# A change to a kernel

A Trainium2 kernel in raw Bass for eight cores. Each change is traced through the code before it is run; then its result is given, and at the end why.

## The inputs

From the reference program:

~~~python
D_MODEL = 1024
BATCH = 2
SEQ = 8192
DEPTH = 1
MLA_HEADS = 8
MLA_Q_LORA = 256
MLA_KV_LORA = 128
MLA_NOPE_DIM = 64
MLA_ROPE_DIM = 32
MLA_V_DIM = 64
FOX_HEADS = 8
FOX_HEAD_DIM = 64
D_FF = 4 * D_MODEL
Q_BLOCK = 128
ROPE_THETA = 10000.0
NORM_EPS = 1e-6
MAX_POS_OFFSET = 1024
FORGET_BIAS_LO = 1.0
FORGET_BIAS_HI = 6.0
IN_SPLITS = (MLA_Q_LORA, MLA_KV_LORA, MLA_ROPE_DIM,
             FOX_HEADS * FOX_HEAD_DIM, FOX_HEADS * FOX_HEAD_DIM, FOX_HEADS * FOX_HEAD_DIM,
             FOX_HEADS, D_MODEL, D_MODEL)
D_IN = sum(IN_SPLITS)
FORGET_COL_START = sum(IN_SPLITS[:6])
kernel_name = "hybrid_mla_fox_gated_block"
def setup_inputs(seed: int = 0) -> dict:
    key = jax.random.key(seed)
    ks = jax.random.split(key, 20)
    L = DEPTH
    def w(k, shape, fan_in):
        return jax.random.normal(k, shape, jnp.float32) * fan_in ** -0.5
    def gain(k, shape):
        return 1.0 + 0.05 * jax.random.normal(k, shape, jnp.float32)
    x = jax.random.normal(ks[0], (BATCH, SEQ, D_MODEL), jnp.float32)
    offset = jax.random.randint(ks[1], (BATCH, 1), 0, MAX_POS_OFFSET, dtype=jnp.int32)
    positions = (offset + jnp.arange(SEQ, dtype=jnp.int32)[None, :]).astype(jnp.int32)
    b_in = 0.02 * jax.random.normal(ks[2], (L, D_IN), jnp.float32)
    forget_bias = jnp.linspace(FORGET_BIAS_LO, FORGET_BIAS_HI, FOX_HEADS, dtype=jnp.float32)
    b_in = b_in.at[:, FORGET_COL_START:FORGET_COL_START + FOX_HEADS].add(forget_bias)
    return {
        "x": x,
        "positions": positions,
        "ln_pre_mix": gain(ks[3], (L, D_MODEL)),
        "ln_post_mix": gain(ks[4], (L, D_MODEL)),
        "ln_pre_mlp": gain(ks[5], (L, D_MODEL)),
        "ln_post_mlp": gain(ks[6], (L, D_MODEL)),
        "w_in": w(ks[7], (L, D_MODEL, D_IN), D_MODEL),
        "b_in": b_in,
        "q_a_norm": gain(ks[8], (L, MLA_Q_LORA)),
        "w_uq": w(ks[9], (L, MLA_Q_LORA, MLA_HEADS * (MLA_NOPE_DIM + MLA_ROPE_DIM)), MLA_Q_LORA),
        "kv_a_norm": gain(ks[10], (L, MLA_KV_LORA)),
        "w_uk": w(ks[11], (L, MLA_KV_LORA, MLA_HEADS * MLA_NOPE_DIM), MLA_KV_LORA),
        "w_uv": w(ks[12], (L, MLA_KV_LORA, MLA_HEADS * MLA_V_DIM), MLA_KV_LORA),
        "w_o_mla": w(ks[13], (L, MLA_HEADS * MLA_V_DIM, D_MODEL), MLA_HEADS * MLA_V_DIM),
        "w_o_fox": w(ks[14], (L, FOX_HEADS * FOX_HEAD_DIM, D_MODEL), FOX_HEADS * FOX_HEAD_DIM),
        "w_out": w(ks[15], (L, D_MODEL, D_MODEL), D_MODEL),
        "w_ff1": w(ks[16], (L, D_MODEL, D_FF), D_MODEL),
        "w_ff2": w(ks[17], (L, D_FF, D_MODEL), D_FF),
    }
~~~

## The kernel

This version passes the check below. Parts that the changes do not touch are left out, as marked.

~~~python
import contextlib
import types
import numpy as np
import ml_dtypes
import concourse.bass as bass
import concourse.mybir as mybir
from concourse.bass_utils import run_bass_kernel_spmd
F32 = mybir.dt.float32
BF16 = mybir.dt.bfloat16
I32 = mybir.dt.int32
AF = mybir.ActivationFunctionType
ALU = mybir.AluOpType
S = 8192
D = 1024
# ... lines 15 to 23 stand in the diff
    __slots__ = ("writers", "readers", "gen_deps")
    def __init__(self, after=()):
        self.writers = list(after)
        self.readers = []
        self.gen_deps = list(after)
def _snap(f):
# ... lines 30 to 32 left out
    for c in f.__closure__:
        try:
            cells.append(types.CellType(c.cell_contents))
        except ValueError:
# ... lines 37 to 58 stand in the diff
        self.dma = dma
        self.cost = 0.0
# ... lines 61 to 66 stand in the diff
        self.dsem = None
        self.dval = 0
        self.dprev = None
class Prog:
    ENGS = ("pe", "act", "dve", "pool", "sp")
    NRING = 12
# ... lines 73 to 76 left out
        self.seg = 0
    def _add(self, eng, fn, reads, writes, dma, cow=(), track=True, n=None):
        i = Ins(eng, _snap(fn), dma)
        i.idx = len(self.ins)
        i.cost = _cost(eng, dma, n)
        i.seg = self.seg
        i.nosig = not track
        deps = {}
# ... lines 85 to 87 left out
        for t in writes:
            g = list(t.writers) + list(t.readers)
            for w in g:
                deps[w.idx] = w
            t.gen_deps = g
# ... lines 93 to 98 stand in the diff
            t.writers = [i]
            t.readers = []
        for t in cow:
            t.writers.append(i)
        deps.pop(i.idx, None)
# ... lines 104 to 109 stand in the diff
        return i
    def op(self, eng, fn, reads=(), writes=(), cow=(), track=True, n=None):
        return self._add(eng, fn, reads, writes, False, cow, track, n)
    def dma(self, q, fn, reads=(), writes=(), cow=()):
        return self._add(q, fn, reads, writes, True, cow)
    def reschedule(self, segs):
# ... lines 116 to 119 left out
        for sg in sorted(by_seg):
            lst = by_seg[sg]
            if sg in segs:
                lst = self._list_schedule(lst)
            new.extend(lst)
        self.ins = new
# ... lines 126 to 204 stand in the diff
                lasts[i.eng] = i
        dmas = [i for i in order if i.dma]
# ... lines 207 to 211 left out
    def barrier(self):
        lasts = [v for v in self.last.values() if v is not None]
        dmas = list(self.dmas_since_barrier)
# ... lines 215 to 223 left out
    def emit(self, sems):
# ... lines 225 to 237 left out
        for i in self.ins:
            if i.dma:
# ... lines 240 to 242 left out
                i.dsem = sems["ring"][i.eng][slot]
# ... lines 244 to 249 left out
        def run_engine(engname, eng):
            waited = {}
            for i in per_eng[engname]:
# ... lines 253 to 256 left out
                for d in deps:
                    if d.dma:
                        s, v = d.dsem, d.dval
                    else:
                        if d.eng == engname and not i.dma and engname == "pe":
                            continue
                        s, v = sems["cnt"][d.eng], d.signo
# ... lines 264 to 266 left out
                for key, (s, v) in need.items():
                    if waited.get(key, 0) >= v:
                        continue
                    eng.wait_ge(s, v)
                    waited[key] = v
# ... lines 272 to 274 left out
                if i.dma:
                    r.then_inc(i.dsem, 16)
# ... lines 277 to 279 left out
class Ring:
    def __init__(self, n):
        self.n = n
        self.toks = [Tok() for _ in range(n)]
        self.i = -1
    def next(self):
        self.i += 1
        k = self.i % self.n
        return k, self.toks[k]
def build_program(dbg=False):
    nc = bass.Bass("TRN2", target_bir_lowering=False)
    P = Prog()
    def din(name, shape, dt=F32):
        return nc.dram_tensor(name, list(shape), dt, kind="ExternalInput")
    def dscr(name, shape, dt):
        return nc.dram_tensor(name, list(shape), dt, kind="Internal")
    xb_h = din("xb", [S, D])
    xo_h = din("xo", [NOWN, D])
    posb_h = din("posb", [128, 64], I32)
    poso_h = din("poso", [128, 16], I32)
    sel_h = din("selT", [128, 32], BF16)
    mask_h = din("maskT", [128, 64], BF16)
    ropec_h = din("ropec", [128, 64])
# ... lines 303 to 310 left out
    w_fk_h = din("w_fk", [4, 128, 1024])
    w_fv_h = din("w_fv", [128, 8 * 512])
    w_fq_h = din("w_fq", [4, 128, 1024])
    w_cq_h = din("w_cq", [128, 8 * 256])
    w_g_h = din("w_g", [2048, 1024])
    w_uq_h = din("w_uq", [128, 2 * 768])
    w_uk_h = din("w_uk", [128, 512])
    w_uv_h = din("w_uv", [128, 512])
    w_om_h = din("w_o_mla", [128, 4 * D])
    w_of_h = din("w_o_fox", [128, 4 * D])
    w_out_h = din("w_out", [128, 8 * D])
    w_ff1_h = din("w_ff1", [128, 8 * DFF])
    w_ff2_h = din("w_ff2", [128, 32 * D])
    out_h = nc.dram_tensor("out", [NOWN, D], F32, kind="ExternalOutput")
    KTf = dscr("KTf", [512, S], BF16).ap()
    KFX = dscr("KFX", [48, S], BF16)
# ... lines 327 to 331 left out
    QFX = dscr("QFX", [48, NOWN], BF16)
    QTm = dscr("QTm", [8, 96, NOWN], BF16).ap()
    SG = dscr("SG", [2, 8, 128, NOWN], BF16).ap()
    OT = dscr("OT", [2, 512, NOWN], F32).ap()
    DEN = dscr("DEN", [4, 16, 512], F32)
# ... lines 337 to 345 stand in the diff
    t_Kf, t_Kx, t_Km, t_KR, t_Vf, t_Vm, t_Qf, t_Qx, t_Qm, t_SG, t_OT, t_DEN = [tok4() for _ in range(12)]
    xb, xo = xb_h.ap(), xo_h.ap()
# ... lines 348 to 356 left out
    with contextlib.ExitStack() as es0:
        sb0 = mk_alloc(es0)
        sems = {"cnt": {}, "ring": {}}
        for e in Prog.ENGS:
            sems["cnt"][e] = es0.enter_context(nc.semaphore("c_" + e))
            sems["ring"][e] = [es0.enter_context(nc.semaphore(f"r_{e}{k}")) for k in range(Prog.NRING)]
        ident = sb0("ident", [128, 128], BF16)
# ... lines 364 to 371 stand in the diff
            gt = sbx(name, [128, len(idxs), D], F32)
            tk = Tok(after)
            for k, gi in enumerate(idxs):
# ... lines 375 to 382 left out
        P.op("dve", lambda e: e.memset(cst[:, 1:2], 1.0), [t_cst], [t_cst])
        def rstd_from_ss(ss_ap, n_feat, reads, rs_out, tok_out):
# ... lines 385 to 391 stand in the diff
                act_acc[0] += act_share[0]
                eng = "act" if act_acc[0] >= 1.0 else "dve"
# ... lines 394 to 402 left out
        def normA(x_ap, x_tok, g_ap, g_tok, xn_t, ring):
            st, st_tok = new_stat()
# ... lines 405 to 433 left out
        NKV = 3
        NQ = 3
        KT = sbX("KT", [96, NKV, 2048], BF16)
        VV = sbX("VV", [128, NKV, 1040], BF16)
        QQ = sbX("QQ", [96, NQ, 512], BF16)
        k_toks = [Tok() for _ in range(NKV)]
# ... lines 440 to 546 left out
        def x_steps(j):
            out = []
            for u in range(16):
                groups = slot_groups(j)
                for gi, grp in enumerate(groups):
                    cols = sum(b[2] for bank in grp for b in bank)
                    def step(u=u, grp=grp, gi=gi, n=len(groups)):
                        qk_exp(j, u, grp, gi == 0, gi == n - 1)
                        if len(infl) > LAG:
                            pv()
                    out.append((2 * cols / 2.4, step))
            return out
# ... lines 559 to 561 left out
        def merge(xs, ys, delay=0.0, end=0.97, after_y=None):
# ... lines 563 to 580 left out
        sbY = mk_alloc(esY)
        XS = 4
        xt = sbY("xt", [128, XS, D], F32)
        xt_ring = Ring(XS)
        xn = sbY("xn", [128, 3, D], BF16)
        xn_ring = Ring(3)
        hT = sbY("hT", [128, 2, 8, 512], BF16)
        hT_toks = [[Tok() for _ in range(4)] for _ in range(2)]
# ... lines 589 to 607 stand in the diff
            normB(xn, xk, xtok, hT[:, p % 2, :, t * 128:(t + 1) * 128], hT_toks[p % 2][t])
        def wtile(name, shape):
            return sbY(name, shape, BF16), Tok()
        def wload(dst, src, tk):
            P.dma("pool", lambda e: e.dma_start(out=dst, in_=src), [], [], [tk])
        wC, t_wC = wtile("wC", [128, 8, 168])
        wfk, _ = wtile("wfk", [128, 4, 8, 128])
        t_wfk = [Tok() for _ in range(4)]
        wfv, t_wfv = wtile("wfv", [128, 8, 512])
        wuk, t_wuk = wtile("wuk", [128, 512])
        wuv, t_wuv = wtile("wuv", [128, 512])
        wfq, _ = wtile("wfq", [128, 4, 8, 128])
# ... lines 620 to 639 stand in the diff
        g_kv = sbY("g_kv", [128, 1], F32)
# ... lines 641 to 650 left out
        for _, h_, off, C_ in col_specs:
            P.dma("sp", lambda e: e.dma_start(out=rowt[r_:r_ + C_, :], in_=bass.AP(h_, off, [[128, C_], [1, 128]])), [], [], [t_rowt])
            colv.append((r_, C_))
            r_ += C_
# ... lines 655 to 662 stand in the diff
        b_fk, b_fq, b_g, g_kv, g_q = [colb[:, a:a + n_] for a, n_ in colv]
# ... lines 664 to 668 left out
        P.op("pool", lambda e: e.affine_select(out=triU[:], in_=onesm[:], pattern=[[1, 128]], compare_op=ALU.is_ge,
# ... lines 670 to 681 stand in the diff
        vmst = sbY("vmst", [128, 8, 260], BF16)
# ... lines 683 to 707 left out
        kfst = sbY("kfst", [24, 2, 512], BF16)
# ... lines 709 to 743 stand in the diff
            ta = eg_ring.toks[0]
            a3 = ang.rearrange("p (n f) -> p n f", n=16)
            posb3 = bass.AP(posf, n0, [[80, 128], [1, 16], [0, 32]])
            invb3 = bass.AP(rc, 0, [[64, 128], [0, 16], [1, 32]])
            shb3 = bass.AP(rc, 32, [[64, 128], [0, 16], [1, 32]])
            P.op("dve", lambda e: e.tensor_tensor(out=a3, in0=posb3, in1=invb3, op=ALU.mult), [t_pos, t_posf], [ta])
            P.op("dve", lambda e: e.tensor_tensor(out=a3, in0=a3, in1=shb3, op=ALU.add), [ta], [ta])
            P.op("dve", lambda e: e.tensor_scalar(out=tq, in0=ang, scalar1=float(1.0 / (2 * PI)), scalar2=None, op0=ALU.mult), [ta], [ta])
            P.op("dve", lambda e: e.tensor_copy(out=ki, in_=tq), [ta], [t_qtmp])
            P.op("dve", lambda e: e.tensor_copy(out=tq, in_=ki), [t_qtmp], [ta])
            P.op("dve", lambda e: e.scalar_tensor_tensor(out=ang, in0=tq, scalar=float(-2 * PI), in1=ang, op0=ALU.mult, op1=ALU.add), [ta], [ta])
            P.op("dve", lambda e: e.tensor_scalar(out=ang, in0=ang, scalar1=-PI, scalar2=PI, op0=ALU.max, op1=ALU.min), [ta], [ta])
            P.op("act", lambda e: e.activation(out=dst, in_=a3, func=AF.Sin), [ta], [tok_dst])
# ... lines 757 to 763 left out
        def chunk_slots(p):
# ... lines 765 to 871 left out
            def uvproj(t):
                yp, _, ytk = ynext()
                P.op("pe", lambda e: e.matmul(yp, lhsT=ckvT[:, t * 128:(t + 1) * 128], rhs=wuv[:], start=True, stop=True), [t_ckvT, t_wuv], [ytk])
                dst = bass.AP(vmst, t * 65, [[8 * 260, 128], [260, 8], [1, 64]])
# ... lines 876 to 878 left out
            K_, V_, U_, C_ = 1.75, 1.75, 0.25, 0.65
            s0 = [(C_, lambda t=t: ckr_mm(t)) for t in range(4)] + [(0.0, ckn_norm), (0.0, f_log), (0.0, rope_k), (K_, lambda: kproj(0))]
            s1 = [(K_, lambda: kproj(1)), (K_, lambda: kproj(2)), (0.3, ckn_T), (K_, lambda: kproj(3)), (0.4, f_cum)]
# ... lines 882 to 896 stand in the diff
            cols = slice(k * 512, (k + 1) * 512)
            hTr = hT_toks[hs]
            def qfox(m):
                yp, _, ytk = ynext()
                for fc in range(8):
                    P.op("pe", lambda e: e.matmul(yp, lhsT=wfq[:, m, fc, :], rhs=hT[:, hs, fc, :], start=(fc == 0), stop=(fc == 7)), hTr + [t_wfq[m]], [ytk])
                sk, stok = kst_ring.next()
                evac_bias(kst[:, sk, :], yp, b_fq[:, m:m + 1], [ytk, t_colb], [stok])
                P.dma("sp", lambda e: e.dma_start(out=QTf[m * 128:(m + 1) * 128, cols], in_=kst[:, sk, :]), [stok], [], [t_Qf[k]])
            def cq_mm(t):
                yp, _, ytk = ynext()
                for fc in range(8):
                    P.op("pe", lambda e: e.matmul(yp[:, 0:256], lhsT=hT[:, hs, fc, t * 128:(t + 1) * 128], rhs=wcq[:, fc, :],
                                                  start=(fc == 0), stop=(fc == 7)), [hTr[t], t_wcq], [ytk], n=256)
                ck, ctok = cq_ring.next()
                P.op("dve", lambda e: e.tensor_tensor(out=cq[:, ck, :], in0=yp[:, 0:256], in1=b_cq[:], op=ALU.add), [ytk, t_bcq], [ctok], n=256)
                st, st_tok = new_stat()
                P.op("act", lambda e: e.activation(out=cqn[:, t, :], in_=cq[:, ck, :], func=AF.Square, accum_out=st[:, 0:1]), [ctok], [st_tok, cqn_toks[t]], n=256)
                rstd_from_ss(st[:, 0:1], 256, [st_tok], st[:, 2:4], st_tok)
                P.op("dve", lambda e: e.tensor_scalar(out=cqn[:, t, :], in0=cq[:, ck, :], scalar1=st[:, 2:3], scalar2=None, op0=ALU.mult),
                     [ctok, st_tok], [cqn_toks[t]], n=256)
            def cq_T(half):
                _, pb, ytk = ynext()
                for tt in range(2):
                    t = half * 2 + tt
                    for lc in range(2):
                        P.op("pe", lambda e: e.transpose(out=pb[:, (lc * 2 + tt) * 128:(lc * 2 + tt + 1) * 128], in_=cqn[:, t, lc * 128:(lc + 1) * 128], identity=ident[:]),
                             [cqn_toks[t], t_ident], [ytk], n=128)
                for lc in range(2):
                    fst = half == 0 and lc == 0
                    P.op("dve", lambda e: e.tensor_scalar(out=cqT[:, lc, half * 256:(half + 1) * 256], in0=pb[:, lc * 256:(lc + 1) * 256], scalar1=g_q[:, lc:lc + 1],
                                                         scalar2=None, op0=ALU.mult), [ytk, t_colb], ([t_cqT] if fst else []), ([] if fst else [t_cqT]), n=256)
            def qfull(t):
                n = 4 * k + t
                for hf in range(2):
                    yp, _, ytk = ynext()
                    for lc in range(2):
# ... lines 934 to 942 stand in the diff
                rr = [t_qf, t_cso]
                P.op("dve", lambda e: e.tensor_tensor(out=qtmp[:, 0], in0=x1, in1=co, op=ALU.mult), rr, [t_qtmp], n=128)
                P.op("dve", lambda e: e.tensor_tensor(out=qtmp[:, 1], in0=x2, in1=sn, op=ALU.mult), rr, [], [t_qtmp], n=128)
                P.op("dve", lambda e: e.tensor_tensor(out=qtmp[:, 2], in0=x2, in1=co, op=ALU.mult), rr, [], [t_qtmp], n=128)
                P.op("dve", lambda e: e.tensor_tensor(out=qtmp[:, 3], in0=x1, in1=sn, op=ALU.mult), rr, [], [t_qtmp], n=128)
                P.op("dve", lambda e: e.tensor_tensor(out=qb3[:, :, 64:80], in0=qtmp[:, 0], in1=qtmp[:, 1], op=ALU.subtract), [t_qtmp], [btok], n=128)
                P.op("dve", lambda e: e.tensor_tensor(out=qb3[:, :, 80:96], in0=qtmp[:, 2], in1=qtmp[:, 3], op=ALU.add), [t_qtmp], [], [btok], n=128)
                P.op("pool", lambda e: e.tensor_copy(out=qb3[:, :, 0:64], in_=q3[:, :, 0:64]), [t_qf], [], [btok])
# ... lines 951 to 958 stand in the diff
            eg_cur = [None]
# ... lines 960 to 971 stand in the diff
                P.op("dve", lambda e: e.tensor_scalar(out=eg[:, ek, hf * 512:(hf + 1) * 512], in0=yp, scalar1=b_g[:, gi:gi + 1], scalar2=-60.0, op0=ALU.add, op1=ALU.max),
                     [ytk, t_colb], ([etk] if hf == 0 else []), ([] if hf == 0 else [etk]))
                if hf:
                    P.op("act", lambda e: e.activation(out=eg[:, ek, :], in_=eg[:, ek, :], func=AF.Exp, scale=-1.0), [etk], [etk], n=1024)
                    P.op("act", lambda e: e.activation(out=eg[:, ek, :], in_=eg[:, ek, :], func=AF.Ln, bias=cst[:, 1:2]), [etk, t_cst], [etk], n=1024)
                    sk, stok = sgst_ring.next()
# ... lines 978 to 1010 stand in the diff
            for t in range(4):
                if p + 1 < 20:
                    out.append((0.0, lambda t=t: sA_normA(p + 1, t)))
# ... lines 1014 to 1029 stand in the diff
        for k in range(1, 4):
            act_share[0] = ACT_SHARE[k]
# ... lines 1032 to 1040 stand in the diff
                if not i.dma and not i.nosig and i.eng not in seen:
                    seen[i.eng] = i
# ... lines 1043 to 1053 left out
        def T2():
            return Tok(aft)
# ... lines 1056 to 1065 left out
        sb3 = mk_alloc(esP)
        wom = sb3("wom", [128, 4, D], BF16)
# ... lines 1068 to 1075 stand in the diff
        otu_ring = Ring2(2)
        rbc = sb3("rbc", [128, 2, 512], F32)
# ... lines 1078 to 1090 left out
        h2n = sb3("h2n", [128, 2, D], BF16)
        h2n_ring = Ring2(2)
        h2st = sb3("h2st", [128, 8, 512], BF16)
# ... lines 1094 to 1099 stand in the diff
            P.op("dve", lambda e: e.reciprocal(out=den[:, dk_, :], in_=den[:, dk_, :]), [dtok], [dtok], n=416)
            P.dma("sp", lambda e: e.dma_start(out=bass.AP(RDN, j * 8192, [[64, 128], [1, 64]]), in_=den[:, dk_, :]), [dtok], [t_RDN])
        def load_ot(j, mixer, kc):
            cols = slice(j * 512, (j + 1) * 512)
            uk, utok = otu_ring.next()
            bk, btok = rbc_ring.next()
# ... lines 1106 to 1159 left out
        def post_steps(j):
# ... lines 1161 to 1163 left out
            for t in range(4):
                out.append((3.7, lambda t=t: W(j, t)))
                if t:
                    out.append((0.6, lambda t=t: WB(j, t - 1)))
            out.append((0.6, lambda: WB(j, 3)))
# ... lines 1169 to 1186 stand in the diff
            st_()
# ... lines 1188 to 1191 left out
        with contextlib.ExitStack() as es3b:
            sb4 = mk_alloc(es3b)
# ... lines 1194 to 1197 left out
            h2T = sb4("h2T", [128, 8, 512], BF16)
            t_h2T = Tok()
            aT = sb4("aT", [128, 32, 512], BF16)
# ... lines 1201 to 1206 stand in the diff
            yo_ring = Ring(2)
            gbcC, t_gbcC = load_gains(sb4, "gbcC", [3])
# ... lines 1209 to 1282 left out
    rc = np.concatenate([invf, invf, np.zeros(16, np.float32), np.full(16, np.pi / 2, np.float32)])
# ... lines 1284 to 1319 left out
        idx = (128 * np.arange(64)[:, None] + 32 * g + np.arange(32)[None, :]).reshape(-1)
# ... lines 1321 to 1334 left out
        b, idx = own_idx[c]
# ... lines 1336 to 1339 left out
~~~

## The check

Each version is built for the chip and then run in the instruction-level simulator with its race detector on. The run must end, and the outputs must be finite and agree with the reference within bounds. A version can fail by a data race, a semaphore race, a deadlock, NaN or inf, wrong values, a read of memory that it has not written, or a refusal by the build. The simulator fills memory that was never written with NaN and refuses most reads of bytes that still belong to an earlier tile. The race detector takes semaphore waits and drains, with what follows from them, as order. Queue order serves between TensorE's matmuls and transposes, except in the row-tile case below; on another engine it does not order a compute instruction's write after an earlier compute instruction's read, whatever the distance. It also counts as data races, when nothing orders them, two engines on one PSUM bank and 32-partition quadrant, reads included; two matmuls from different row tiles of one tiling mode into one bank and quadrant; and two Pool instructions in which different Q7 cores both read or both write the same 16 partitions, the cores being counted from each operand's start partition. A wait on an engine's compute instruction covers its earlier compute instructions. Most reads of SBUF or PSUM bytes last written under another tensor's name are refused, padding included.

## Change 1, to the kernel above

~~~diff
--- before.py
+++ after.py
@@ -15,9 +15,9 @@
 NOWN = 2048
 DFF = 4096
 MASKV = -3.0e5
-RESCHED_SEGS = (0, 3, 4)
+RESCHED_SEGS = (0, 1)
 EPS = 1e-6
-ACT_SHARE = (0.5, 0.3, 0.2, 0.1)
+ACT_SHARE = (0.7, 0.4, 0.2, 0.1)
 PI = float(np.pi)
 C_CQ, C_CKV, C_KR, C_FQ, C_FK, C_FV, C_F, C_GA, C_GB = 0, 256, 384, 416, 928, 1440, 1952, 1960, 2984
 class Tok:
@@ -37,22 +37,29 @@
             cells.append(c)
     return types.FunctionType(f.__code__, f.__globals__, f.__name__, f.__defaults__, tuple(cells))
 _DEF_N = {"pe": 512, "act": 512, "dve": 512, "pool": 1024, "sp": 512}
+WINDOW = 700
+LAT = 170.0
+DMA_RATE = 230.0
+DMA_FIX = 1900.0
+class _Cap:
+    def dma_start(self, out=None, in_=None, **kw):
+        return max(out.nbytes(), in_.nbytes())
 def _cost(eng, dma, n):
     if dma:
-        return 600.0 if eng == "pool" else 60.0
+        return 560.0 if eng == "pool" else 320.0
     if n is None:
         n = _DEF_N[eng]
     if eng == "pe":
-        return max(n, 64) / 2.4 + 4.0
+        return max(n, 64) / 2.4 + 3.0
     if eng == "act":
-        return n / 1.2 + 170.0
+        return n / 1.2 + 100.0
     if eng == "dve":
-        return n / 0.96 + 100.0
+        return n / 0.96 + 90.0
     if eng == "pool":
-        return n / 0.9 + 150.0
+        return n / 0.46 + 150.0
     return 50.0
 class Ins:
-    __slots__ = ("eng", "fn", "idx", "deps", "sig", "signo", "dma", "dsem", "dval", "dprev", "cost", "seg", "bar", "nosig")
+    __slots__ = ("eng", "fn", "idx", "deps", "sig", "signo", "dma", "dsem", "dval", "dprev", "cost", "seg", "bar", "nosig", "nb")
     def __init__(self, eng, fn, dma):
         self.eng = eng
         self.fn = fn
@@ -61,6 +68,7 @@
         self.seg = 0
         self.bar = False
         self.nosig = False
+        self.nb = 0
         self.deps = []
         self.sig = False
         self.signo = 0
@@ -93,6 +101,8 @@
         for t in cow:
             for w in t.gen_deps:
                 deps[w.idx] = w
+            if eng == "pe" and t.writers and t.writers[-1].eng == "pe":
+                deps[t.writers[-1].idx] = t.writers[-1]
         for t in reads:
             t.readers.append(i)
         for t in writes:
@@ -104,6 +114,7 @@
         i.deps = list(deps.values())
         self.ins.append(i)
         if dma:
+            i.nb = i.fn(_Cap())
             self.dmas_since_barrier.append(i)
         elif track:
             self.last[eng] = i
@@ -126,79 +137,99 @@
         for k, i in enumerate(new):
             i.idx = k
     def _list_schedule(self, lst):
-        LAT = 150.0
-        DMA_LAT = 2500.0
         bars = [i for i in lst if i.bar]
         ops = [i for i in lst if not i.bar]
-        inseg = {id(i) for i in ops}
-        users = {id(i): [] for i in ops}
-        indeg = {}
-        for i in ops:
-            k = 0
+        pos = {id(i): k for k, i in enumerate(ops)}
+        users = [[] for _ in ops]
+        indeg = [0] * len(ops)
+        for k, i in enumerate(ops):
             for d in i.deps:
-                if id(d) in inseg:
-                    users[id(d)].append(i)
-                    k += 1
-            indeg[id(i)] = k
-        start, fin = {}, {}
-        depready = {}
+                p = pos.get(id(d))
+                if p is not None:
+                    users[p].append(k)
+                    indeg[k] += 1
+        fin = [0.0] * len(ops)
+        depready = [0.0] * len(ops)
+        done = [False] * len(ops)
         ready = {e: [] for e in self.ENGS}
-        for i in ops:
-            if indeg[id(i)] == 0:
-                depready[id(i)] = 0.0
-                ready[i.eng].append(i)
+        for k, i in enumerate(ops):
+            if indeg[k] == 0:
+                ready[i.eng].append(k)
         eng_free = {e: 0.0 for e in self.ENGS}
         dma_hist = {e: [] for e in self.ENGS}
+        pipe = 0.0
+        best = {}
+        stale = set(self.ENGS)
         order = []
+        lo = 0
+        lo_seen = -1
         remaining = len(ops)
         while remaining:
-            best = None
+            if lo != lo_seen:
+                for e in self.ENGS:
+                    if best.get(e) is None or ready[e] and len(ready[e]) > 0:
+                        stale.add(e)
+                lo_seen = lo
+            lim = lo + WINDOW
+            for e in stale:
+                cand = None
+                ef = eng_free[e]
+                h = dma_hist[e]
+                hl = h[len(h) - self.NRING] if len(h) >= self.NRING else 0.0
+                for k in ready[e]:
+                    if k >= lim:
+                        continue
+                    st = depready[k]
+                    if ops[k].dma and hl > st:
+                        st = hl
+                    if st < ef:
+                        st = ef
+                    if cand is None or (st, k) < cand:
+                        cand = (st, k)
+                best[e] = cand
+            stale = set()
+            pick = None
             for e in self.ENGS:
-                rl = ready[e]
-                if not rl:
-                    continue
-                ef = eng_free[e]
-                cand = None
-                for i in rl:
-                    st = depready[id(i)]
-                    if i.dma:
-                        h = dma_hist[e]
-                        if len(h) >= self.NRING:
-                            st = max(st, h[len(h) - self.NRING])
-                    st = max(st, ef)
-                    key = (st, i.idx)
-                    if cand is None or key < cand[0]:
-                        cand = (key, i)
-                if best is None or cand[0] < best[0]:
-                    best = cand
-            (st, _), i = best
-            ready[i.eng].remove(i)
-            start[id(i)] = st
+                c = best[e]
+                if c is not None and (pick is None or c < pick):
+                    pick = c
+            st, k = pick
+            i = ops[k]
+            e = i.eng
+            ready[e].remove(k)
+            stale.add(e)
             if i.dma:
-                eng_free[i.eng] = st + i.cost
-                f = st + i.cost + DMA_LAT
-                dma_hist[i.eng].append(f)
+                eng_free[e] = st + i.cost
+                pipe = max(pipe, st + i.cost) + i.nb / DMA_RATE
+                f = pipe + DMA_FIX
+                dma_hist[e].append(f)
             else:
                 f = st + i.cost
-                eng_free[i.eng] = f
-            fin[id(i)] = f
+                eng_free[e] = f
+            fin[k] = f
+            done[k] = True
+            while lo < len(ops) and done[lo]:
+                lo += 1
             order.append(i)
             remaining -= 1
-            for u in users[id(i)]:
-                indeg[id(u)] -= 1
-                if indeg[id(u)] == 0:
+            for u in users[k]:
+                indeg[u] -= 1
+                if indeg[u] == 0:
+                    w = ops[u]
                     dr = 0.0
-                    for d in u.deps:
-                        if id(d) in inseg:
-                            if d.eng == u.eng == "pe" and not u.dma:
-                                t = fin[id(d)]
-                            else:
-                                t = fin[id(d)] + LAT
+                    for d in w.deps:
+                        p = pos.get(id(d))
+                        if p is not None:
+                            t = fin[p]
+                            if not (ops[p].eng == "pe" and w.eng == "pe"):
+                                t += LAT
                             if t > dr:
                                 dr = t
-                    depready[id(u)] = dr
-                    ready[u.eng].append(u)
-        self.sim_end = max(fin.values()) if fin else 0.0
+                    depready[u] = dr
+                    ready[w.eng].append(u)
+                    stale.add(w.eng)
+        self.sim_end = max(fin) if fin else 0.0
+        self.sim_fin = {id(i): fin[k] for k, i in enumerate(ops)}
         lasts = {}
         for i in order:
             if not i.dma and not i.nosig:
@@ -337,9 +368,8 @@
     RDN = dscr("RDN", [4, 16, 512], F32)
     X1 = dscr("X1", [NOWN, D], F32).ap()
     H2T = dscr("H2T", [4, 128, 8 * 512], BF16).ap()
-    WGb = dscr("WGb", [2048, 1024], BF16).ap()
     FF2b = dscr("FF2b", [128, 32 * D], BF16).ap()
-    t_WGb, t_FF2b = Tok(), Tok()
+    t_FF2b = Tok()
     t_X1, t_H2T, t_out, t_RDN = [Tok() for _ in range(4)]
     def tok4():
         return [Tok() for _ in range(4)]
@@ -364,8 +394,6 @@
         identf = sb0("identf", [128, 128], F32)
         cst = sb0("cst", [128, 4], F32)
         stat = sb0("stat", [128, 64], F32)
-        junk = sb0("junk", [128, D], BF16)
-        t_junk = [Tok(), Tok()]
         t_ident, t_identf, t_cst = [Tok() for _ in range(3)]
         gain_hs = [g_pre_mix_h, g_post_mix_h, g_pre_mlp_h, g_post_mlp_h]
         def load_gains(sbx, name, idxs, after=()):
@@ -385,7 +413,7 @@
             P.op("act", lambda e: e.activation(out=rs_out[:, 1:2], in_=ss_ap, func=AF.Ln, scale=1.0 / n_feat, bias=cst[:, 0:1]),
                  reads + [t_cst], [tok_out], n=1)
             P.op("act", lambda e: e.activation(out=rs_out[:, 0:1], in_=rs_out[:, 1:2], func=AF.Exp, scale=-0.5), [tok_out], [tok_out], n=1)
-        act_share = [0.5]
+        act_share = [ACT_SHARE[0]]
         act_acc = [0.0]
         def evac_copy(out_ap, in_ap, reads, writes, eng=None, cow=(), n=512):
             if eng is None:
@@ -589,19 +617,16 @@
         gbcA, t_gbcA = load_gains(sbY, "gbcA", [0])
         seq = []
         for k in range(4):
-            seq += [4 * k, 4 * k + 1, 4 * k + 2, 16 + k, 4 * k + 3]
+            seq += [4 * k, 4 * k + 1, 4 * k + 2, 4 * k + 3, 16 + k]
         tilesA, normed = {}, {}
-        def sA_load(p):
+        def sA_load(p, t):
             ci = seq[p]
             src, r0 = (xb, ci * 512) if ci < 16 else (xo, (ci - 16) * 512)
-            lst = []
-            for t in range(4):
-                k, tk = xt_ring.next()
-                P.dma("sp", lambda e: e.dma_start(out=xt[:, k, :], in_=src[r0 + t * 128:r0 + (t + 1) * 128, :]), [], [tk])
-                lst.append((k, tk))
-            tilesA[p] = lst
+            k, tk = xt_ring.next()
+            P.dma("sp", lambda e: e.dma_start(out=xt[:, k, :], in_=src[r0 + t * 128:r0 + (t + 1) * 128, :]), [], [tk])
+            tilesA[(p, t)] = (k, tk)
         def sA_normA(p, t):
-            k, tk = tilesA[p][t]
+            k, tk = tilesA[(p, t)]
             normed[(p, t)] = normA(xt[:, k, :], tk, gbcA[:, 0, :], t_gbcA, xn, xn_ring)
         def sA_normB(p, t):
             xk, xtok = normed[(p, t)]
@@ -620,20 +645,16 @@
         t_wfq = [Tok() for _ in range(4)]
         wcq, t_wcq = wtile("wcq", [128, 8, 256])
         wuq, t_wuq = wtile("wuq", [128, 2, 768])
-        NWG = 4
-        wG, _ = wtile("wG", [128, NWG, 1024])
-        wG_ring = Ring(NWG)
-        sA_load(0)
+        wG, _ = wtile("wG", [128, 16, 1024])
+        t_wG = [Tok() for _ in range(16)]
+        for t in range(4):
+            sA_load(0, t)
         wload(wC[:].rearrange("p a b -> p (a b)"), w_c_h.ap(), t_wC)
-        for m in range(4):
-            wload(wfk[:, m].rearrange("p a b -> p (a b)"), w_fk_h.ap()[m], t_wfk[m])
-        wload(wfv[:].rearrange("p a b -> p (a b)"), w_fv_h.ap(), t_wfv)
-        wload(wuk[:], w_uk_h.ap(), t_wuk)
-        wload(wuv[:], w_uv_h.ap(), t_wuv)
-        wload(wcq[:].rearrange("p a b -> p (a b)"), w_cq_h.ap(), t_wcq)
-        for m in range(4):
-            wload(wfq[:, m].rearrange("p a b -> p (a b)"), w_fq_h.ap()[m], t_wfq[m])
-        wload(wuq[:].rearrange("p a b -> p (a b)"), w_uq_h.ap(), t_wuq)
+        pref = [lambda: wload(wcq[:].rearrange("p a b -> p (a b)"), w_cq_h.ap(), t_wcq)]
+        pref += [lambda m=m: wload(wfq[:, m].rearrange("p a b -> p (a b)"), w_fq_h.ap()[m], t_wfq[m]) for m in range(4)]
+        pref += [lambda: wload(wuq[:].rearrange("p a b -> p (a b)"), w_uq_h.ap(), t_wuq)]
+        def wg_load(gi):
+            wload(wG[:, gi, :], w_g_h.ap()[gi * 128:(gi + 1) * 128, :], t_wG[gi])
         b_fk = sbY("b_fk", [128, 4], F32)
         b_fq = sbY("b_fq", [128, 4], F32)
         b_g = sbY("b_g", [128, 16], F32)
@@ -655,8 +676,24 @@
         nrow = r_
         P.dma("sp", lambda e: e.dma_start(out=b_ckr[:, 0:160], in_=bcast_rows(b_in_h, C_CKV, 160)), [], [], [t_bckr])
         P.dma("sp", lambda e: e.dma_start(out=b_ckr[:, 160:168], in_=bcast_rows(b_in_h, C_F, 8)), [], [], [t_bckr])
+        for m in range(4):
+            wload(wfk[:, m].rearrange("p a b -> p (a b)"), w_fk_h.ap()[m], t_wfk[m])
+        wload(wfv[:].rearrange("p a b -> p (a b)"), w_fv_h.ap(), t_wfv)
+        wload(wuk[:], w_uk_h.ap(), t_wuk)
+        wload(wuv[:], w_uv_h.ap(), t_wuv)
         P.dma("sp", lambda e: e.dma_start(out=b_fv[:], in_=bcast_rows(b_in_h, C_FV, 512)), [], [], [t_bfv])
         P.dma("sp", lambda e: e.dma_start(out=b_cq[:], in_=bcast_rows(b_in_h, C_CQ, 256)), [], [], [t_bcq])
+        csb = sbY("csb", [128, 64, 32], F32)
+        cso = sbY("cso", [128, 16, 32], F32)
+        posi = sbY("posi", [128, 80], I32)
+        posf = sbY("posf", [128, 80], F32)
+        rc = sbY("rc", [128, 64], F32)
+        t_pos, t_posf, t_cso = Tok(), Tok(), Tok()
+        t_csb = [Tok() for _ in range(4)]
+        P.dma("sp", lambda e: e.dma_start(out=posi[:, 0:64], in_=posb_h.ap()), [], [], [t_pos])
+        P.dma("sp", lambda e: e.dma_start(out=posi[:, 64:80], in_=poso_h.ap()), [], [], [t_pos])
+        P.dma("sp", lambda e: e.dma_start(out=rc[:], in_=ropec_h.ap()), [], [], [t_pos])
+        P.op("dve", lambda e: e.tensor_copy(out=posf[:], in_=posi[:]), [t_pos], [t_posf], n=80)
         yp, _, ytk = ynext()
         P.op("pe", lambda e: e.matmul(yp[:, 0:nrow], lhsT=rowt[0:nrow, :], rhs=identf[0:nrow, 0:nrow], start=True, stop=True), [t_rowt, t_identf], [ytk], n=64)
         P.op("dve", lambda e: e.tensor_copy(out=colb[:, 0:nrow], in_=yp[:, 0:nrow]), [ytk], [t_colb], n=32)
@@ -670,12 +707,7 @@
                                               fill=0.0, base=0, channel_multiplier=-1), [t_onesm], [t_tri])
         P.op("dve", lambda e: e.tensor_copy(out=IE[:, 0:128], in_=identf[:]), [t_identf], [], [t_IE], n=128)
         P.dma("sp", lambda e: e.dma_start(out=IE[:, 128:160], in_=sel_h.ap()), [], [], [t_IE])
-        P.op("pool", lambda e: e.memset(KT[0:24, 0, :], 1.0), [], [k_toks[0]])
-        for q in range(4):
-            P.dma("sp", lambda e: e.dma_start(out=KFX.ap()[24:48, q * 2048:(q + 1) * 2048], in_=KT[0:24, 0, :]), [k_toks[0]], [], [t_Kx[q]])
-        for q in range(4):
-            P.dma("sp", lambda e: e.dma_start(out=QFX.ap()[0:24, q * 512:(q + 1) * 512], in_=KT[0:24, 0, 0:512]), [k_toks[0]], [], [t_Qx[q]])
-        NKST = 8
+        NKST = 6
         kst = sbY("kst", [128, NKST, 512], BF16)
         kst_ring = Ring(NKST)
         vst = sbY("vst", [128, 8, 260], BF16)
@@ -709,35 +741,25 @@
         kfst_ring = Ring(2)
         qfst = sbY("qfst", [24, 2, 512], BF16)
         qfst_toks = [Tok(), Tok()]
-        csb = sbY("csb", [128, 64, 32], F32)
-        cso = sbY("cso", [128, 16, 32], F32)
-        posi = sbY("posi", [128, 80], I32)
-        posf = sbY("posf", [128, 80], F32)
-        rc = sbY("rc", [128, 64], F32)
-        t_pos, t_posf, t_cso = Tok(), Tok(), Tok()
-        t_csb = [Tok() for _ in range(4)]
         cq = sbY("cq", [128, 2, 256], F32)
+        NEG = 1
         cq_ring = Ring(2)
         cqn = sbY("cqn", [128, 4, 256], BF16)
         cqn_toks = [Tok() for _ in range(4)]
         cqT = sbY("cqT", [128, 2, 512], BF16)
         t_cqT = Tok()
-        qf = sbY("qf", [128, 768], F32)
-        t_qf = Tok()
         qtmp = sbY("qtmp", [128, 4, 8, 16], F32)
         t_qtmp = Tok()
-        qb = sbY("qb", [128, 4, 768], BF16)
-        qb_toks = [Tok() for _ in range(4)]
-        qmst = sbY("qmst", [96, 2, 8, 128], BF16)
-        qmst_ring = Ring(2)
-        eg = sbY("eg", [128, 2, 1024], F32)
-        eg_ring = Ring(2)
+        qb = sbY("qb", [128, 2, 768], BF16)
+        qb_toks = [Tok() for _ in range(2)]
+        qmst = sbY("qmst", [96, 1, 8, 128], BF16)
+        qmst_ring = Ring(1)
+        eg = sbY("eg", [128, NEG, 1024], F32)
+        eg_ring = Ring(NEG)
+        qf = eg[:, 0, 0:768]
+        t_qf = eg_ring.toks[0]
         sgst = sbY("sgst", [128, 2, 1024], BF16)
         sgst_ring = Ring(2)
-        P.dma("sp", lambda e: e.dma_start(out=posi[:, 0:64], in_=posb_h.ap()), [], [], [t_pos])
-        P.dma("sp", lambda e: e.dma_start(out=posi[:, 64:80], in_=poso_h.ap()), [], [], [t_pos])
-        P.dma("sp", lambda e: e.dma_start(out=rc[:], in_=ropec_h.ap()), [], [], [t_pos])
-        P.op("dve", lambda e: e.tensor_copy(out=posf[:], in_=posi[:]), [t_pos], [t_posf], n=80)
         def rope_piece(dst, tok_dst, n0):
             ang, tq = eg[:, 0, 0:512], eg[:, 0, 512:1024]
             ki = qtmp[:].rearrange("p a b c -> p (a b c)").bitcast(I32)
@@ -882,15 +904,6 @@
             s2 = [(V_, lambda: vproj(0)), (U_, lambda: ukproj(0)), (U_, lambda: ukproj(1)), (V_, lambda: vproj(1)), (0.3, krot_T), (U_, lambda: ukproj(2)), (U_, lambda: ukproj(3))]
             s3 = [(V_, lambda: vproj(2)), (0.6, f_T), (U_, lambda: uvproj(0)), (U_, lambda: uvproj(1)), (V_, lambda: vproj(3)), (U_, lambda: uvproj(2)), (U_, lambda: uvproj(3))]
             return [s0, s1, s2, s3]
-        wg_held = {}
-        def wg_load(k, gi):
-            gk, gtk = wG_ring.next()
-            if k == 0:
-                P.dma("pool", lambda e: e.dma_start(out=wG[:, gk, :], in_=w_g_h.ap()[gi * 128:(gi + 1) * 128, :]), [], [gtk])
-                P.dma("sp", lambda e: e.dma_start(out=WGb[gi * 128:(gi + 1) * 128, :], in_=wG[:, gk, :]), [gtk], [], [t_WGb])
-            else:
-                P.dma("sp", lambda e: e.dma_start(out=wG[:, gk, :], in_=WGb[gi * 128:(gi + 1) * 128, :]), [t_WGb], [gtk])
-            wg_held[(k, gi)] = (gk, gtk)
         def q_slots(p):
             k = seq[p] - 16
             hs = p % 2
@@ -934,9 +947,9 @@
                         P.op("pe", lambda e: e.matmul(yp[:, 0:384], lhsT=cqT[:, lc, t * 128:(t + 1) * 128], rhs=wuq[:, lc, hf * 384:(hf + 1) * 384],
                                                       start=(lc == 0), stop=(lc == 1)), [t_cqT, t_wuq], [ytk], n=384)
                     evac_copy(qf[:, hf * 384:(hf + 1) * 384], yp[:, 0:384], [ytk], ([t_qf] if hf == 0 else []), cow=([] if hf == 0 else [t_qf]), n=384)
-                btok = qb_toks[t]
-                q3 = qf[:].rearrange("p (h d) -> p h d", h=8)
-                qb3 = qb[:, t, :].rearrange("p (h d) -> p h d", h=8)
+                btok = qb_toks[t % 2]
+                q3 = qf.rearrange("p (h d) -> p h d", h=8)
+                qb3 = qb[:, t % 2, :].rearrange("p (h d) -> p h d", h=8)
                 x1, x2 = q3[:, :, 64:80], q3[:, :, 80:96]
                 sn = bass.AP(cso, n * 32, [[16 * 32, 128], [0, 8], [1, 16]])
                 co = bass.AP(cso, n * 32 + 16, [[16 * 32, 128], [0, 8], [1, 16]])
@@ -951,8 +964,8 @@
             def q_T(t):
                 _, pb, ytk = ynext()
                 for h in range(8):
-                    P.op("pe", lambda e: e.transpose(out=pb[0:96, h * 128:(h + 1) * 128], in_=qb[:, t, h * 96:(h + 1) * 96], identity=ident[:]),
-                         [qb_toks[t], t_ident], [ytk], n=128)
+                    P.op("pe", lambda e: e.transpose(out=pb[0:96, h * 128:(h + 1) * 128], in_=qb[:, t % 2, h * 96:(h + 1) * 96], identity=ident[:]),
+                         [qb_toks[t % 2], t_ident], [ytk], n=128)
                 mk, mtk = qmst_ring.next()
                 evac_copy(qmst[:, mk], pb[0:96, :].rearrange("p (h t) -> p h t", h=8), [ytk], [mtk], n=1024)
                 P.dma("sp", lambda e: e.dma_start(out=QTm[:, :, k * 512 + t * 128:k * 512 + (t + 1) * 128].rearrange("h r c -> r h c"), in_=qmst[:, mk]), [mtk], [], [t_Qm[k]])
@@ -960,12 +973,9 @@
             def gate(gi):
                 mixer, oc = gi // 8, gi % 8
                 hf = gi % 2
-                gk, gtk = wg_held[(k, gi)]
                 yp, _, ytk = ynext()
                 for fc in range(8):
-                    P.op("pe", lambda e: e.matmul(yp, lhsT=wG[:, gk, fc * 128:(fc + 1) * 128], rhs=hT[:, hs, fc, :], start=(fc == 0), stop=(fc == 7)), hTr + [gtk], [ytk])
-                if gi + NWG < 16:
-                    wg_load(k, gi + NWG)
+                    P.op("pe", lambda e: e.matmul(yp, lhsT=wG[:, gi, fc * 128:(fc + 1) * 128], rhs=hT[:, hs, fc, :], start=(fc == 0), stop=(fc == 7)), hTr + [t_wG[gi]], [ytk])
                 if hf == 0:
                     eg_cur[0] = eg_ring.next()
                 ek, etk = eg_cur[0]
@@ -978,33 +988,59 @@
                     P.op("act", lambda e: e.activation(out=sgst[:, sk, :], in_=eg[:, ek, :], func=AF.Exp, scale=-1.0), [etk], [stok], n=1024)
                     P.dma("sp", lambda e: e.dma_start(out=SG[mixer, oc - 1:oc + 1, :, cols].rearrange("c p x -> p c x"),
                                                       in_=sgst[:, sk, :].rearrange("p (c x) -> p c x", c=2)), [stok], [], [t_SG[k]])
-            def wg_first():
-                for gi in range(NWG):
-                    wg_load(k, gi)
             G_ = 1.75
-            s0 = [(0.0, wg_first)] + [(0.95, lambda t=t: cq_mm(t)) for t in range(4)] + [(G_, lambda m=m: qfox(m)) for m in range(4)]
-            s1 = [(0.3, lambda: cq_T(0)), (0.3, lambda: cq_T(1))] + [(G_, lambda g=g: gate(g)) for g in range(0, 2)] + \
-                 [(0.7, lambda: qfull(0))] + [(G_, lambda g=g: gate(g)) for g in range(2, 4)]
-            s2 = []
-            for t in range(1, 4):
-                s2 += [(0.7, lambda t=t: qfull(t)), (G_, lambda g=2 + 2 * t: gate(g)), (G_, lambda g=3 + 2 * t: gate(g)), (0.5, lambda t=t - 1: q_T(t))]
-            s3 = [(G_, lambda g=g: gate(g)) for g in range(10, 12)] + [(0.5, lambda: q_T(3))] + [(G_, lambda g=g: gate(g)) for g in range(12, 16)]
+            s0 = [(0.95, lambda t=t: cq_mm(t)) for t in range(4)] + [(G_, lambda m=m: qfox(m)) for m in range(4)] + \
+                 [(0.3, lambda: cq_T(0)), (0.3, lambda: cq_T(1))]
+            for t in range(4):
+                s0.append((0.7, lambda t=t: qfull(t)))
+                if t:
+                    s0.append((0.5, lambda t=t: q_T(t - 1)))
+            s0.append((0.5, lambda: q_T(3)))
+            s1, s2, s3 = [[(G_, lambda g=g: gate(g)) for g in range(*r)] for r in ((0, 5), (5, 10), (10, 16))]
             return [s0, s1, s2, s3]
         for t in range(4):
             sA_normA(0, t)
             sA_normB(0, t)
-        sA_load(1)
+        for t in range(4):
+            sA_load(1, t)
         rope_piece(csb[:, 0:16, :], t_csb[0], 0)
-        rope_piece(cso[:], t_cso, 64)
-        for q in range(1, 4):
-            rope_piece(csb[:, 16 * q:16 * q + 16, :], t_csb[q], 16 * q)
-        ff2_pref = list(range(8))
-        def emit_ff2(n=1):
+        MAGIC = 12582912.0
+        def rope_pool(dst, tok_dst, n0):
+            kq = eg[:, 0, 0:512].rearrange("p (n f) -> p n f", n=16)
+            ta = eg_ring.toks[0]
+            posb3 = bass.AP(posf, n0, [[80, 128], [1, 16], [0, 32]])
+            invb3 = bass.AP(rc, 0, [[64, 128], [0, 16], [1, 32]])
+            shb3 = bass.AP(rc, 32, [[64, 128], [0, 16], [1, 32]])
+            P.op("pool", lambda e: e.tensor_tensor(out=dst, in0=posb3, in1=invb3, op=ALU.mult), [t_pos, t_posf], [tok_dst], n=512)
+            P.op("pool", lambda e: e.tensor_tensor(out=dst, in0=dst, in1=shb3, op=ALU.add), [tok_dst], [tok_dst], n=512)
+            P.op("pool", lambda e: e.tensor_scalar(out=kq, in0=dst, scalar1=float(1.0 / (2 * PI)), scalar2=MAGIC, op0=ALU.mult, op1=ALU.add), [tok_dst], [ta], n=512)
+            P.op("pool", lambda e: e.tensor_scalar(out=kq, in0=kq, scalar1=-MAGIC, scalar2=float(-2 * PI), op0=ALU.add, op1=ALU.mult), [ta], [ta], n=512)
+            P.op("pool", lambda e: e.tensor_tensor(out=dst, in0=dst, in1=kq, op=ALU.add), [ta, tok_dst], [tok_dst], n=512)
+            P.op("pool", lambda e: e.tensor_scalar(out=dst, in0=dst, scalar1=-PI, scalar2=PI, op0=ALU.max, op1=ALU.min), [tok_dst], [tok_dst], n=512)
+        def rope_rest(k):
+            if k < 3:
+                rope_pool(csb[:, 16 * k + 16:16 * k + 32, :], t_csb[k + 1], 16 * k + 16)
+            elif k == 3:
+                rope_pool(cso[:], t_cso, 64)
+            else:
+                P.op("act", lambda e: e.activation(out=csb[:, 16:64, :], in_=csb[:, 16:64, :], func=AF.Sin), t_csb[1:4], t_csb[1:4], n=1536)
+                P.op("act", lambda e: e.activation(out=cso[:], in_=cso[:], func=AF.Sin), [t_cso], [t_cso], n=512)
+        pref += [lambda g=g: wg_load(g) for g in range(16)]
+        def ff2_cast(i_):
+            P.dma("pool", lambda e: e.dma_start(out=FF2b[i_ * 4:(i_ + 1) * 4, :].rearrange("p (k d) -> (p k) d", d=D),
+                                                in_=w_ff2_h.ap()[i_ * 4:(i_ + 1) * 4, :].rearrange("p (k d) -> (p k) d", d=D)), [], [], [t_FF2b])
+        pref2 = [lambda i=i: ff2_cast(i) for i in range(32)]
+        def emit_pref(lst, n):
             for _ in range(n):
-                if ff2_pref:
-                    i_ = ff2_pref.pop(0)
-                    P.dma("pool", lambda e: e.dma_start(out=FF2b[i_ * 16:(i_ + 1) * 16, :].rearrange("p (k d) -> (p k) d", d=D),
-                                                        in_=w_ff2_h.ap()[i_ * 16:(i_ + 1) * 16, :].rearrange("p (k d) -> (p k) d", d=D)), [], [], [t_FF2b])
+                if lst:
+                    lst.pop(0)()
+        def ones_rows():
+            P.op("pool", lambda e: e.memset(KT[0:24, 0, :], 1.0), [], [k_toks[0]])
+            for q in range(4):
+                P.dma("sp", lambda e: e.dma_start(out=KFX.ap()[24:48, q * 2048:(q + 1) * 2048], in_=KT[0:24, 0, :]), [k_toks[0]], [], [t_Kx[q]])
+            for q in range(4):
+                P.dma("sp", lambda e: e.dma_start(out=QFX.ap()[0:24, q * 512:(q + 1) * 512], in_=KT[0:24, 0, 0:512]), [k_toks[0]], [], [t_Qx[q]])
+        pref.insert(0, ones_rows)
         def y_steps(p):
             slots = chunk_slots(p) if seq[p] < 16 else q_slots(p)
             out = []
@@ -1014,16 +1050,27 @@
                 out += slots[t]
                 if p + 1 < 20:
                     out.append((0.5, lambda t=t: sA_normB(p + 1, t)))
-            if p + 2 < 20:
-                out.append((0.0, lambda: sA_load(p + 2)))
-            if p >= 6:
-                out.append((0.0, emit_ff2))
+                if p + 2 < 20:
+                    out.append((0.0, lambda t=t: sA_load(p + 2, t)))
+                if p == 1:
+                    out.append((0.0, lambda t=t: rope_rest(t)))
+                if p == 2 and t == 0:
+                    out.append((0.0, lambda: rope_rest(4)))
+                if p < 6:
+                    out.append((0.0, lambda: emit_pref(pref, 1)))
+                elif p >= 10:
+                    out.append((0.0, lambda: emit_pref(pref2, 1)))
             return out
-        def tile_steps(k):
-            return [s_ for p in range(5 * k, 5 * k + 5) for s_ in y_steps(p)]
-        for _, st_ in tile_steps(0):
+        yl = []
+        marks = []
+        for p in range(20):
+            st_ = y_steps(p)
+            if seq[p] >= 16:
+                n0 = next(i for i, s_ in enumerate(st_) if s_[0] == 1.75 and i > 16)
+                marks.append(len(yl) + n0)
+            yl += st_
+        for _, st_ in yl[:marks[0]]:
             st_()
-        P.seg += 1
         yb["list"] = y_own
         n_of = [16 * (j + 1) for j in range(4)]
         first_of = [sum(n_of[:j]) for j in range(5)]
@@ -1032,9 +1079,9 @@
             piece_lim[0] = first_of[k]
             def open_next():
                 piece_lim[0] = first_of[k + 1]
-            merge(x_steps(k - 1), tile_steps(k), after_y=open_next)
+            merge(x_steps(k - 1), yl[marks[k - 1]:(marks[k] if k < 3 else len(yl))], after_y=open_next)
         act_share[0] = 0.0
-        emit_ff2(100)
+        emit_pref(pref2, 100)
         def soft_after():
             seen = {}
             for i in reversed(P.ins):
@@ -1068,8 +1115,10 @@
         wof = sb3("wof", [128, 4, D], BF16)
         wout = sb3("wout", [128, 8, D], BF16)
         t_wom, t_wof, t_wout = T2(), T2(), T2()
-        for wt_, wh_, tk_ in ((wom, w_om_h, t_wom), (wof, w_of_h, t_wof), (wout, w_out_h, t_wout)):
-            P.dma("pool", lambda e: e.dma_start(out=wt_[:].rearrange("p a b -> p (a b)"), in_=wh_.ap()), [], [], [tk_])
+        wo_steps = []
+        for wt_, wh_, tk_, nk in ((wom, w_om_h, t_wom, 4), (wof, w_of_h, t_wof, 4), (wout, w_out_h, t_wout, 8)):
+            for kc in range(nk):
+                wo_steps.append((1.0, lambda wt_=wt_, wh_=wh_, tk_=tk_, kc=kc: P.dma("pool", lambda e: e.dma_start(out=wt_[:, kc, :], in_=wh_.ap()[:, kc * D:(kc + 1) * D]), [], [], [tk_])))
         otm = sb3("otm", [128, 2, 4, 512], BF16)
         otm_tok = T2()
         otu = sb3("otu", [128, 2, 512], F32)
@@ -1094,6 +1143,8 @@
         h2st_toks = [T2() for _ in range(4)]
         gbcB, t_gbcB = load_gains(sb3, "gbcB", [1, 2], aft)
         sg_loaded = {}
+        junk = sb3("junk", [128, D], BF16)
+        t_junk = [T2()]
         def load_den(j):
             dk_, dtok = den_ring.next()
             P.dma("sp", lambda e: e.dma_start(out=den[:, dk_, :], in_=bass.AP(DEN, j * 8192, [[64, 128], [1, 64]])), [t_DEN[j]], [dtok])
@@ -1169,18 +1220,16 @@
             return out
         def ff1_load(kc):
             P.dma("pool", lambda e: e.dma_start(out=wff1[:, kc, :], in_=w_ff1_h.ap()[:, kc * DFF:(kc + 1) * DFF]), [], [], [t_wff1])
-        ps = []
+        ps = [(14.0, lambda: None)] + [(3.0, s_) for _, s_ in wo_steps]
         for j in range(3):
             ps_j = post_steps(j)
             for kc in range(3):
                 if 3 * j + kc < 8:
                     ps_j.insert(11 + 4 * kc, (0.0, lambda n=3 * j + kc: ff1_load(n)))
             ps += ps_j
-        P.seg += 1
         piece_lim[0] = len(pieces)
-        merge(x_steps(3), ps, delay=0.05, end=0.96)
+        merge(x_steps(3), ps, end=0.96)
         x_flush()
-        P.seg += 1
         yb["list"] = y_all
         act_share[0] = 0.5
         for _, st_ in post_steps(3):
@@ -1201,6 +1250,8 @@
             aT_toks = [Tok() for _ in range(32)]
             rl = sb4("rl", [128, 2, 512], BF16)
             rl_ring = Ring(2)
+            junk = sb4("junk2", [128, D], BF16)
+            t_junk = [Tok(), Tok()]
             x1l = sb4("x1l", [128, 2, D], F32)
             x1l_ring = Ring(2)
             yo = sb4("yo", [128, 2, D], F32)
~~~

### Trace

1. The hunks in order.
 - Constants: RESCHED_SEGS (0, 1), ACT_SHARE, cost figures, WINDOW 700, `_Cap`, `nb`.
 - `_add`: a cow write by PE now depends on the last PE writer. DMAs get a byte count.
 - `_list_schedule`: rewritten with a window and a DMA pipe.
 - `WGb` removed. `junk` moves from sb0 to sb3 and sb4.
 - `seq`: the own tile goes after four chunks. `sA_load` works per tile t.
 - `wG` grows from a ring of 4 to [128, 16, 1024] with sixteen tokens. wcq, wfq, wuq and wG loads become closures in `pref`.
 - Rope buffers allocated earlier. `kst`, `qb`, `qmst`, `eg` shrink, and `qf` aliases `eg`.
 - `q_slots`: all q work in s0, gates in s1 to s3. `rope_pool` and `ones_rows` added.
 - `y_steps`: one `emit_pref` per t. Tile lists split at `marks`.
 - Three `P.seg += 1` removed, output weights loaded in pieces, post merge altered.

2. Scheduler progress. Can the window leave nothing to pick? `lo` is the oldest undone instruction, its dependencies are all older and therefore done, so it is in `ready`, and `lo < lo + WINDOW`. When `lo` moves, every engine with ready work becomes stale and is evaluated again. No stall comes from here.

3. PE accumulation order under rescheduling. Matmuls on a y bank each name `[ytk]` in writes, so they chain. Cow writers on PE now chain through `deps[t.writers[-1].idx]`. Emission still skips PE-to-PE waits and uses queue order, which the check accepts for TensorE. This closes.

4. Rope. `rope_pool` computes x/(2π) + 12582912, which rounds to an integer in fp32, then subtracts and multiplies by -2π. All operands are SBUF, which Pool may touch, and all start at partition 0, so each Q7 core keeps its own partitions. Tokens: `tok_dst` is written, `ta` covers `eg`. Blocks 1 to 3 and `cso` are filled at p = 1, and Sin runs at p = 2, t = 0. Block 1 of `csb` serves chunks 4 to 7, first met at p = 5; `cso` is first read at p = 4. Both are traced later than their writers. Closed.

5. `qf` shares `eg[:, 0]` and its token, with NEG = 1. The first evacuation in `qfull` writes `[t_qf]`, so it waits for the readers of the last gate pair, and gate 0 writes `etk`, the same token, so it waits for the rotations. `qb` has two slots: `q_T(t - 1)` is traced after `qfull(t)`, and `qfull(t + 1)` reuses the slot of t - 1 after it. Closed.

6. Prefetch order, question: is every weight's load traced before its first reader? `pref` after the insert at 0 is: 0 `ones_rows`; 1 wcq; 2 to 5 wfq[0..3]; 6 wuq; 7 + g for wG[g], g = 0 to 15. That is 23 entries. `if p < 6: ... emit_pref(pref, 1)` pops one per (p, t), so entry 4p + t goes at the end of group t of step list p.
 - p = 0: ones, wcq, wfq0, wfq1.
 - p = 1: wfq2, wfq3, wuq, wG0.
 - p = 2: wG1 to wG4.
 - p = 3: wG5 to wG8.
 - p = 4: wG9, wG10, wG11, wG12.
 - p = 5: wG13, wG14, wG15, then nothing.

7. The readers. `seq` begins 0, 1, 2, 3, 16, so the first own tile is p = 4. Its groups are s0 (cq, qfox, qfull, q_T), s1 gates 0 to 4, s2 gates 5 to 9, s3 gates 10 to 15. The body of `y_steps` for each t is normA, `out += slots[t]`, normB, load, prefetch. Traced order at p = 4:
 - s0, then wG9.
 - gates 0 to 4, then wG10. wG0 to wG4 came at p = 1 and 2.
 - gates 5 to 9, then wG11. wG9 was popped after s0, so gate 9 is served.
 - gates 10 to 15, then wG12. Gates 10 and 11 are served.
 Gate 12 is traced before wG12, and gates 13, 14, 15 before loads that come only in p = 5. wcq, wfq and wuq are all earlier than p = 4 and are fine.

8. Does the split by `marks` alter this? In the p = 4 list, index 0 is normA, 1 to 4 cq_mm, 5 to 8 qfox (cost 1.75, but not > 16), 9 to 18 cq_T, qfull and q_T, 19 normB, 20 load, 21 prefetch, 22 normA, 23 gate 0. So marks[0] falls on gate 0, and the first merge takes the gates with the later prefetch steps. The body of `merge` is left out, but it is handed one y list whose loads come after these gates.

9. What does the token do? Gate 12 reads `hTr + [t_wG[gi]]`. `t_wG[12]` is a plain `Tok()` with no writers, so the read adds no dependency and no wait. `wload` passes the token as cow: `for w in t.gen_deps: deps[w.idx] = w`, and gen_deps is empty. The readers list is not consulted for cow, so the DMA does not wait for gate 12 either. The eight matmuls of gate 12 and the DMA into `wG[:, 12, :]` touch the same SBUF bytes with no edge in either direction.

10. Could another wait order them? The wG12 semaphore is waited on by its token's later readers, the gates of p = 9, or by the ring reuse twelve Pool DMAs later. After wG12 the Y work adds only three Pool DMAs (wG13 to wG15) until p = 10, so the ring wait comes long after. The Trainium skill's DMA page says that data is known to have landed only at the full semaphore count, so issuing early is no order. Pool compute that PE waits on does not cover an asynchronous DMA.

11. Which symptom comes first? The scheduler sees the wG12 load as ready at time 0, held back only by `k >= lim`. It is traced just after s3, so it will probably be hoisted ahead of gate 12 in Pool's queue. The bytes are then likely written, finite and unordered with the matmul read: a data race. If a load such as wG15, well over a hundred instructions later, is still outside the window, the gate's read is of bytes never written, but that is a later gate, and its load is unordered too.

12. Soft release of Y memory. `soft_after` picks the last traced instruction per engine, and that segment is now reordered. Could an older Y instruction follow it? The one-slot `eg` chain and the y-bank ring hold most of them back. Lines of it are left out, so it stays a possible second fault, met much later.

13. Space. wG adds 24 KiB; junk 2, qf 3, qb 3, qmst 2, eg 4 and kst 2 KiB give back 16. The remaining buffers are partly left out, so the total cannot be formed.

14. Weighing. The missing order between gates 12 to 15 of the first own tile and their weight loads holds on every schedule. An unwritten read is the alternative symptom if the loads are not hoisted. The forecast is a data race on `wG`.

Verdict before the run: it fails with a data race (chance of passing: 5 in 100).

### Result

The version failed with a data race.

~~~text
RaceCondition: Single-core race (core 0)
READ(wG) without proper synchronization with prior op WRITE(wG) that updates r_pool2 to 48, but this READ only waited on r_pool2 >= 32. The prior op is SDMA packets on SWDGE queue 0 (qPoolDynamic) engines 0,1,2,3,4,5,6,7,8,9,10,11,12,13,14,15 (#26 on engine 0).
Prior Instruction I-26757 :  PL DMACopy out=[dt.bfloat16@wG_set+12288:[[16384, 128], [1, 1024]]] in=[dt.float32@w_g_set+1572864:[[1024, 128], [1, 1024]]] queue=qPoolDynamic mode=Copy oob_is_err=True cce_op=AluOpType.bypass single_packet=False ant_dge_precooked=False  update:S[r_pool2]+=16
Current Instruction I-4623 :  PE Matmult out=[dt.float32@yb0_set:[[512, 128], [1, 512]]] in=[dt.bfloat16@hT_set:[[8192, 128], [1, 512]], dt.bfloat16@wG_set+12288:[[16384, 128], [1, 128]]] start_tensor_calc=True stop_tensor_calc=False tile_size=(128, 128) tile_position=(0, 0)  update:S[c_pe]++1
~~~

## Trying a fix

Steps 7 and 9 found this fault. Element offset 12288 in `wG` is slot 12, and source offset 1572864 is row 1536, gate 12's weights. Its DMA raises `r_pool2` to 48; the PE matmul waited only for 32. Gates 12 to 15 need their loads traced first.

~~~diff
--- before.py
+++ after.py
@@ -1058,5 +1058,5 @@
                     out.append((0.0, lambda: rope_rest(4)))
                 if p < 6:
-                    out.append((0.0, lambda: emit_pref(pref, 1)))
+                    out.append((0.0, lambda: emit_pref(pref, 2)))
                 elif p >= 10:
                     out.append((0.0, lambda: emit_pref(pref2, 1)))
~~~

Two pops per group empty the 23 entries in p = 0 to 2, so each of the sixteen `t_wG` tokens has its writer before p = 4 and every gate waits. Step counts and `marks` stay the same, and no space is added. The remaining risk is a second fault: `soft_after` takes the last traced instructions of a part that is now reordered, which could leave freed Y memory unordered. Chance of passing: 70 in 100.

The patched version passed the check.

The run confirms that `emit_pref(pref, 2)` ends the race and that the doubt about `soft_after` brought no report; the patched version was not run on a chip. It cures the fault: gates 12 to 15 now wait for their own loads. It gives up part of the spread of the prefetch, whose 23 entries are now traced within p = 0 to 2.

## Why change 1 failed

The deciding rule is in the code's `_add`: a read takes its dependencies from the writers its token has when it is traced, and a later cow write by Pool looks only at `gen_deps`, never at the token's present readers. The loop for the reads lies in the left-out lines 85 to 87; that it takes the token's writers is inferred, and the message, with a wait for 32 where 48 was needed, agrees. Before the change, `wg_load` ran ahead of each gate, and `wg_held` gave the gate the token of that load. The Trainium skill's DMA page says only the full semaphore count shows that data landed, so a chip could read incomplete weights (not run).

The trace in hindsight. Steps 6, 7 and 9 decided it. Step 11 is false where it says "held back only by `k >= lim`": a load is also delayed by `hl`, the ring history, and `ef`, the engine's free time. The unwritten-read alternative in step 11 was a guess; the run reported the race first. The doubt in step 12 about `soft_after` rested on left-out lines; the patched version ran with the same lines and the simulator reported no race there, which settles nothing for the chip. Step 8 also leaned on the left-out `merge`.

To carry over. When loads become a prefetch list popped a few per step and tokens are filled by tracing order, number each pop against the first traced reader of each slot, since a read traced before its load never waits for that load.
